# A change to a kernel

A Trainium2 kernel in raw Bass. Each change is traced through the code before it is run; then its result is given, and at the end why.

## The inputs

From the reference program:

~~~python
D_MODEL = 1024
BATCH = 1
SEQ = 1024
DEPTH = 2
GLA_HEADS = 4
GLA_DV = D_MODEL // 8
GLA_DK = GLA_DV // 2
GLA_LOWRANK = 16
GLA_TAU = 16.0
GLA_CHUNK = 64
DIFF_HEADS = 4
DIFF_DV = D_MODEL // 8
DIFF_DQK = DIFF_DV // 2
Q_BLOCK = 128
REL_BUCKETS = 32
REL_MAX_DIST = 128
MIX_WIDTH = GLA_HEADS * GLA_DV + DIFF_HEADS * DIFF_DV
D_FF = -(-8 * D_MODEL // (3 * 256)) * 256
RMS_EPS = 1e-6
IN_SIZES = [
    GLA_HEADS * GLA_DK,
    GLA_HEADS * GLA_DK,
    GLA_HEADS * GLA_DV,
    GLA_HEADS * GLA_DV,
    GLA_LOWRANK,
    DIFF_HEADS * 2 * DIFF_DQK,
    DIFF_HEADS * 2 * DIFF_DQK,
    DIFF_HEADS * DIFF_DV,
]
IN_WIDTH = sum(IN_SIZES)
IN_SPLITS = [int(s) for s in np.cumsum(IN_SIZES)[:-1]]
kernel_name = "hymba_gla_diffattn_t5bias_sandwich_adaln"
_drawn_inputs = setup_inputs
def setup_inputs(seed: int = 0) -> dict:
    key = jax.random.key(seed)
    ks = jax.random.split(key, 16)
    f32 = jnp.float32
    nrm = lambda k, shape, s: jax.random.normal(k, shape, f32) * s
    return {
        "x": nrm(ks[0], (BATCH, SEQ, D_MODEL), 1.0),
        "c": nrm(ks[1], (BATCH, D_MODEL), 1.0),
        "w_mod": nrm(ks[2], (DEPTH, D_MODEL, 6 * D_MODEL), 0.5 * D_MODEL ** -0.5),
        "b_mod": nrm(ks[3], (DEPTH, 6 * D_MODEL), 0.02),
        "norm_gains": 1.0 + nrm(ks[4], (DEPTH, 4, D_MODEL), 0.05),
        "w_in": nrm(ks[5], (DEPTH, D_MODEL, IN_WIDTH), D_MODEL ** -0.5),
        "w_gla_gate": nrm(ks[6], (DEPTH, GLA_LOWRANK, GLA_HEADS * GLA_DK), GLA_LOWRANK ** -0.5),
        "b_gla_gate": nrm(ks[7], (DEPTH, GLA_HEADS * GLA_DK), 0.1),
        "gla_norm": 1.0 + nrm(ks[8], (DEPTH, GLA_DV), 0.05),
        "diff_lambda": nrm(ks[9], (DEPTH, 4, DIFF_DQK), 0.1),
        "diff_norm": 1.0 + nrm(ks[10], (DEPTH, DIFF_DV), 0.05),
        "rel_bias": nrm(ks[11], (REL_BUCKETS, DIFF_HEADS), 0.5),
        "w_out": nrm(ks[12], (DEPTH, MIX_WIDTH, D_MODEL), MIX_WIDTH ** -0.5),
        "w_gate_up": nrm(ks[13], (DEPTH, D_MODEL, 2 * D_FF), D_MODEL ** -0.5),
        "w_down": nrm(ks[14], (DEPTH, D_FF, D_MODEL), D_FF ** -0.5),
    }
def setup_inputs(seed=0):
    import zlib
    import numpy as np
    out = dict(_drawn_inputs(seed))
    spreads = {}
    factors = {'b_gla_gate': 3.736, 'gla_norm': 4.142, 'diff_lambda': 4.811, 'diff_norm': 3.144}
    for name, (base, spread) in spreads.items():
        noise = np.random.default_rng([zlib.crc32(name.encode()), seed]).standard_normal(out[name].shape)
        drawn = base * np.exp(spread * noise) if base else spread * noise
        out[name] = __import__('jax').numpy.asarray(drawn.astype(out[name].dtype))
    for name, factor in factors.items():
        out[name] = (out[name] * factor).astype(out[name].dtype)
    return out
~~~

## The kernel

This version passes the check below. Parts that the changes do not touch are left out, as marked.

~~~python
import math
import numpy as np
import concourse.bass as bass
from concourse import mybir
from contextlib import ExitStack
F32 = mybir.dt.float32
F32R = mybir.dt.float32r
ACT = mybir.ActivationFunctionType
ALU = mybir.AluOpType
AX = mybir.AxisListType
D = 1024
S = 1024
L = 2
P = 128
KT = D // P
NT = S // P
HALF = 512
LOW = 16
# ... lines 19 to 22 left out
FF = -(-8 * D // (3 * 256)) * 256
JT = FF // P
# ... lines 25 to 33 left out
N_OUT = N_COL + 16
N_FF = N_OUT + KT
N_DOWN = N_FF + 2 * JT
GROUPS = ((0, 1, 2), (3, 4, 5), (6, 7))
DSTEPS = len(GROUPS) * JT
SLOTS = N_DOWN + DSTEPS
MODS = 6 * KT
SLOT = KT * P
assert SLOTS % 2 == 0 and N_DOWN % 2 == 0
# ... lines 43 to 45 left out
P_A, P_B, P_G = 0, 8, 16
P_GN, P_DN, P_LAM, P_BG, NPAR = 48, 49, 50, 51, 53
R_BM, R_GAIN, R_REST, NKEPT = 0, MODS, MODS + 4 * KT, MODS + 4 * KT + 5
MOD1 = 2 * KT
MOD2 = MODS - MOD1
MRING = 4
ACCS = MODS // KT
COLUMNS = (("gr", 0), ("gr", 1), ("gr", 2), ("gr", 3), ("q", 0), ("k", 0), ("v", 0), ("q", 1),
           ("k", 1), ("v", 1), ("q", 2), ("k", 2), ("v", 2), ("q", 3), ("k", 3), ("v", 3))
EARLY = 4
STEPS = (((3, 3), (3, 3), (0, 0), (0, 2), (3, 3), (3, 3), (2, 0), (0, 0)),
         ((0, 2), (3, 2), (3, 3), (3, 3), (3, 2), (3, 3), (3, 2), (3, 2)),
         ((0, 3), (3, 2), (3, 4), (3, 3), (4, 3), (3, 4), (3, 2), (4, 4)),
         ((0, 4), (4, 0), (0, 0), (0, 0), (0, 0), (0, 0), (0, 0), (0, 0)))
O_AT = (2, 3, 0, 4, 5, 1)
def steps_before(h, b, part):
    return EARLY + sum(sum(p) for hh in range(h) for p in STEPS[hh]) + sum(
        sum(p) for p in STEPS[h][:b]) + (STEPS[h][b][0] if part else 0)
def halves_ended(h, b):
    a = steps_before(h, b, 0)
    return range(a // 8, (a + sum(STEPS[h][b])) // 8)
Y_PAIR = ((0, 1, 2, 3, 0, 1, 0, 1), (0, 1, 2, 3, 0, 1, 2, 3))
T_PAIR = ((2, 2, 2, 0, 1, 0, 2, 3), (2, 2, 3, 2, 3, 2, 3, 2))
T_AFTER = ((2, 2, 2, 4, 5, 4, 6, 7), (2, 2, 3, 2, 3, 2, 3, 2))
VK = 4
C_ID, C_MASK, C_LAM = 0, P, 2 * P
NCONST = 2 * P + 2 * L
NROW = 2 * (KT * 4) + 2 * L
def layer_constants():
    c = np.zeros((P, NCONST), np.float32)
    j, q = np.arange(P)[:, None], np.arange(P)[None, :]
    c[:, C_ID:C_ID + P] = j == q
    c[:, C_MASK:C_MASK + P] = (j <= q) & (j // CH == q // CH)
    for l in range(L):
        lam = 0.8 - 0.6 * math.exp(-0.3 * l)
        c[:, C_LAM + 2 * l] = lam
        c[:, C_LAM + 2 * l + 1] = 1.0 - lam
    exact = BUCKETS // 2
    hot = np.zeros((BUCKETS + 1, 3 * P), np.float32)
    for at in range(3 * P - 1):
        d = 2 * P - 1 - at
        n = max(d, 0)
        b = n if n < exact else min(BUCKETS - 1, exact + int(
            np.float32(np.log(np.float32(n) / np.float32(exact)))
            / np.float32(math.log(MAX_DIST / exact)) * np.float32(BUCKETS - exact)))
        hot[b, at] += 1.0
# ... lines 92 to 95 left out
def build(nc, x, c, w_mod, b_mod, gains, w_in, w_gate, b_gate, gla_norm, lam_w, diff_norm,
          rel_bias, w_out, w_gu, w_down, consts, onehot, skew, gates, out):
    ctx = ExitStack()
    with ctx:
        floor = -(-nc.sbuf_base // 32) * 32
        where = {"top": floor}
        def sb(name, shape, dt=F32, over=None, skip=0):
            if over is None:
                at = where[name] = where["top"]
                where["top"] += -(-math.prod(shape[1:]) // 8) * 32
            else:
                at = where[over] + 4 * skip
            return nc.alloc_sbuf_tensor_at(name, shape, dt, offset=at)
        def sem(name):
            return ctx.enter_context(nc.semaphore(name))
        hT = sb("hT", [P, 2, KT, S], F32R)
        wsp = sb("wsp", [P, 2, 2, SLOT], F32R)
        raw = sb("raw", [P, 2, SLOT])
        F = sb("F", [P, JT * S])
        W = sb("W", [P, 5 * 1024])
        cst = sb("cst", [P, NCONST])
        ones = sb("ones", [P, P])
        kept = sb("kept", [P, L, NKEPT])
        cur = sb("cur", [P, NPAR])
        gaT = sb("gaT", [LOW, 2, S], F32R)
# ... lines 121 to 126 stand in the diff
        nmod = sb("nmod", [P, MODS])
        mhalf = sb("mhalf", [P, 32])
        st = sb("st", [P, 96])
        ast = sb("ast", [P, 56])
        ps = ctx.enter_context(nc.psum_tensor("ps", [P, 8, 512], F32))
        ident = cst[:, C_ID:C_ID + P]
        gmask = cst[:, C_MASK:C_MASK + P]
        Fq, Fgv, Fsr, Fgq, Fgk, Flg = 0, 8192, 12288, 16384, 18432, 20480
        Fk, Fv = (4096, 6144), (5120, 7168)
        Fp, Fat = 16384, 20480
        Fx, Fxn, Fv4, Fj = 0, 8192, 16384, 20480
        gb = W[:, 0:1024]
        xt = [W[:, 1024:2048], W[:, 2048:3072], W[:, 3072:4096]]
        acts = F.rearrange("p (k s) -> p k s", k=JT)
        def block4(k):
            return acts[:, k:k + 4, 0:2 * P]
        tmp = [[W[:, 4096:5120], F[:, 21504:22528]],
               [W[:, 4096:5120].rearrange("p (a n) -> p a n", a=8), acts[:, 0:8, 2 * P:3 * P]]]
        xn = [[F[:, 0:1024], F[:, 1024:2048]], [block4(0), block4(4)]]
# ... lines 146 to 156 left out
        def wdown(s, z):
# ... lines 158 to 160 left out
            return hT[:, z, k:k + 4, 6 * P:8 * P].rearrange("p a (b n) -> p a b n", b=2)
# ... lines 162 to 175 left out
        own_ring = [F[:, 4096 + SLOT * z:4096 + SLOT * (z + 1)] for z in range(MRING)]
        own_acc = [F[:, SLOT * z:SLOT * z + SLOT] for z in range(MOD2 // KT)]
        own_sum = [F[:, P * q:P * q + P] for q in range(MOD2)]
        next_ring = [F[:, (JT - MRING + z) * S:(JT - MRING + 1 + z) * S] for z in range(MRING)]
        next_acc = [W[:, 3072 + SLOT * z:3072 + SLOT * z + SLOT] for z in range(2)]
# ... lines 181 to 184 left out
        mod_first = ([F[:, 8192 + 2048 * z:10240 + 2048 * z] for z in range(6)]
                     + [W[:, 2432:4480], raw.rearrange("p r n -> p (r n)")])
# ... lines 187 to 190 left out
        s_raw = [sem("s_raw0"), sem("s_raw1")]
        s_rd = [sem("s_rd0"), sem("s_rd1"), sem("s_rd2")]
        s_hi, s_lo = sem("s_hi"), sem("s_lo")
        s_pe = sem("s_pe")
# ... lines 195 to 213 left out
        s_xn, s_tr, s_v, s_va = sem("s_xn"), sem("s_tr"), sem("s_v"), sem("s_va")
# ... lines 215 to 241 left out
        def raw_in(l, n):
            return l * (8 * N_DOWN) + 16 * (n // 2 + 1)
# ... lines 244 to 246 left out
        def raw_down(s, a, b):
# ... lines 248 to 250 left out
            return raw[:, r, :].rearrange("p (a b n) -> p a b n", a=a, b=b)
        def kn(a):
            return a.rearrange("p (k n) -> p k n", k=KT)
# ... lines 254 to 263 left out
        def evacuated(l, f, hf=1):
            return l * 24 + (f + 1 if f < NT else NT + 2 * (f - NT) + hf + 1)
# ... lines 266 to 275 left out
        def wait_y(eng, l, c, t):
            if c == 0 and t == 2:
                eng.wait_ge(s_pe, l * SLOTS + N_OUT + KT + CREDIT)
            elif c == 0:
                eng.wait_ge(s_y, l * 12 + (t + 1 if t < 2 else t))
            elif t in (2, 5, 7):
                eng.wait_ge(s_pe, l * SLOTS + N_DOWN + JT * (t // 3 + 1) + CREDIT)
            else:
                eng.wait_ge(s_y, l * 12 + 7 + t - t // 3 + 1)
        def down_step(l, s):
            return l * SLOTS + N_DOWN + s
# ... lines 287 to 296 left out
        def _(sp):
# ... lines 298 to 321 left out
            wgu = w_gu.rearrange("l (k p) c -> p l k c", p=P)
            wdn = w_down.rearrange("l (k p) c -> p l k c", p=P)
            sp.wait_ge(s_mfd, 1)
            for l in range(0, L):
                def load(g, r, dst, src):
                    sp.wait_ge(s_lo, g + 1)
                    apart(sp)
                    sp.dma_start(dst, src).then_inc(s_raw[r], 16)
                def columns(n, c0, w=P):
                    r = n % 2
                    load(l * SLOTS + n, r,
                         raw[:, r, 0:KT * w].rearrange("p (k n) -> p k n", k=KT),
                         win[:, l, :, bass.ds(c0, w)])
                def own_mods(share):
                    for q in share:
                        if q >= MRING:
                            sp.wait_ge(s_mod, q - MRING + 1)
                        c0 = MOD1 * P + q // KT * SLOT
                        sp.dma_start(own_ring[q % MRING], mods[:, l, q % KT, c0:c0 + SLOT]
# ... lines 341 to 344 left out
                columns(N_GA, C_GA, LOW)
                columns(N_GK0, C_GK)
                load(l * SLOTS + N_WG, 0, raw[0:LOW, 0, 0:256], w_gate[l])
                columns(N_GK1, C_GK + P)
                if l == 0:
                    sp.wait_ge(s_xn, 8)
                    own_mods(range(MRING))
                for n, c0 in ((N_GQ0, C_GQ), (N_GQ1, C_GQ + P)):
                    columns(n, c0)
                    own_mods(ring_after(n))
                for i in range(4):
                    n = N_GV + i
                    load(l * SLOTS + n, n % 2,
                         raw[:, n % 2, :].rearrange("p (k n) -> p k n", k=2),
                         win[:, l, 2 * i:2 * i + 2, C_GV:C_GV + 512])
                    own_mods(ring_after(n))
                for f in range(16):
                    n = N_COL + f
                    kind, h = COLUMNS[f]
                    columns(n, {"gr": C_GR, "q": C_DQ, "k": C_DK, "v": C_DV}[kind] + h * P)
                    own_mods(ring_after(n))
                for k in range(KT):
                    n = N_OUT + k
                    load(l * SLOTS + n, n % 2, raw[:, n % 2, :], wo[:, l, k, :])
                for j in range(JT):
                    for r in range(2):
                        n = N_FF + 2 * j + r
                        c0 = j * P + r * FF
                        load(l * SLOTS + n, r, kn(raw[:, r, :]), wgu[:, l, :, c0:c0 + P])
                    for q in range(4 * j, 4 * j + 4):
                        if l + 1 < L and q < MODS:
                            if q < MRING:
                                sp.wait_ge(s_xss, yj(l, 0, 7) + 1)
                            else:
                                sp.wait_ge(s_mod, next_mod(l, q - MRING))
                            c0 = q // KT * SLOT
                            sp.dma_start(next_ring[q % MRING], mods[:, l + 1, q % KT, c0:c0 + SLOT]
                                         ).then_inc(s_mn[q % MRING], 16)
                for s in range(DSTEPS):
                    sp.wait_ge(s_lo, l * SLOTS + N_DOWN + s + (1 if s < JT + 2 else 0))
                    apart(sp)
                    sp.dma_start(raw_down(s, 4, 2) if raw_of(s) == 2 else raw[:, raw_of(s), :],
                                 wdn[:, l, s % JT, :].rearrange("p (a b n) -> p a b n", a=4, b=2)
                                 if raw_of(s) == 2 else wdn[:, l, s % JT, :]
                                 ).then_inc(s_rd[raw_of(s)], 16)
        @block.gpsimd
        def _(pool):
            def load_x(src, pairs):
                for i in pairs:
                    apart(pool)
                    pool.dma_start(F[:, 2048 * i:2048 * i + 2048].rearrange("p (t d) -> p t d", t=2),
# ... lines 396 to 423 left out
            for l in range(0, L):
# ... lines 425 to 428 left out
                pool.wait_ge(s_pe, l * SLOTS + N_WG + 1 + CREDIT)
# ... lines 430 to 497 left out
        def _(act):
            def hi(l, n, np_=P, w=SLOT):
                r = n % 2
                act.wait_ge(s_raw[r], raw_in(l, n))
                act.wait_ge(s_pe, l * SLOTS + n + 1)
                nc.scalar.activation(wsp[0:np_, r, 0, 0:w], raw[0:np_, r, 0:w],
                                     ACT.Copy).then_inc(s_hi, 1)
            def hi_ff(l, i, q):
                n0 = N_FF + q + 2
                r = n0 % 2
                act.wait_ge(s_raw[r], l * (8 * N_DOWN) + i * 32 + 16 * (n0 // 2 + 1))
                act.wait_ge(s_pe, l * SLOTS + i * 4 + (n0 + 1))
                nc.scalar.activation(wsp[:, r, 0, :], raw[:, r, :], ACT.Copy).then_inc(s_hi, 1)
            def pair(r):
                return ps[:, 2 * r:2 * r + 2, :].rearrange("p a b -> p (a b)")
# ... lines 513 to 516 left out
            for l in range(0, L):
# ... lines 518 to 529 left out
                def turned_va(j, a, src, o):
# ... lines 531 to 535 left out
                    last.then_inc(s_va, 1)
                def norm_va(c, t):
# ... lines 538 to 540 left out
                    turned_va(j, P_A + 24 * (1 - c), pair(T_PAIR[1 - c][t]),
                              lambda k: col_tile(vt[c][t % 2], c, k))
                def norm_hi(c, t):
                    j = nj(l, c, t)
                    act.wait_ge(s_va, j + 1)
                    act.wait_ge(s_v, j + 1)
                    to = hT[:, 0, :, t * P:t * P + P]
# ... lines 548 to 550 left out
                    else:
                        src = kn(vt[c][t % 2])
                    nc.scalar.activation(to, src, ACT.Copy).then_inc(s_hh, 1)
                def as_junk(c, a):
                    return a.rearrange("p (a n) -> p a n", a=4) if c else a
                def y_square(c, t, prior, count):
                    act.wait_ge(prior, count)
                    wait_y(act, l, c, t)
                    nc.scalar.activation(junk[c], as_junk(c, pair(Y_PAIR[c][t])), ACT.Square,
# ... lines 560 to 567 left out
                def hT_hi(c0, t):
                    act.wait_ge(s_tr, l * 16 + c0 + t + 1)
                    if t == 0:
                        if c0 == 0:
                            act.wait_ge(s_par, l * 2 + 2)
                    if t >= 4:
                        act.wait_ge(s_hl, l * 16 + c0 + t - 3)
                    a = P_A + (24 if c0 else 0)
                    for k in range(VK, KT):
                        o = Fv4 + D * (t % 4) + P * k
                        last = nc.scalar.activation(F[:, o:o + P], pair(t % 4)[:, P * k:P * k + P],
                                                    ACT.Identity, scale=cur[:, a + k:a + k + 1],
                                                    bias=cur[:, a + KT + k:a + KT + k + 1])
                    last.then_inc(s_va, 1)
                    act.wait_ge(s_va, l * 16 + c0 + t + 1)
                    act.wait_ge(s_v, l * 16 + c0 + t + 1)
                    nc.scalar.activation(hT[:, 0, :, t * P:t * P + P],
                                         F[:, Fv4 + D * (t % 4):Fv4 + D * (t % 4) + D]
                                         .rearrange("p (k n) -> p k n", k=KT),
                                         ACT.Copy).then_inc(s_hh, 1)
                for t in range(NT if l == 0 else 0):
                    hT_hi(0, t)
                act.wait_ge(s_pe, l * SLOTS + 1 + CREDIT)
                hi(l, N_WG, LOW, 256)
                nc.scalar.activation(gaT[:, 0, :], pair(0)[0:LOW], ACT.Copy).then_inc(s_gah, 1)
                for n, dst in ((N_GK0, Fgk), (N_WG, None), (N_GK1, Fgk + S), (N_GQ0, Fgq),
                               (N_GQ1, Fgq + S)):
                    act.wait_ge(s_pe, l * SLOTS + n + 1 + CREDIT)
                    hi(l, n + 2)
                    if dst is not None:
                        b = {N_GK0: 1, N_GK1: 0, N_GQ0: 1, N_GQ1: 0}[n]
                        nc.scalar.activation(F[:, dst:dst + S], pair(b), ACT.Copy).then_inc(s_tev, 1)
# ... lines 600 to 630 left out
                def column_out(f):
                    act.wait_ge(s_pe, l * SLOTS + N_COL + f + 1 + CREDIT)
                    if l == 0 and f == NT // 2:
                        act.wait_ge(s_ma, 1)
                    nc.scalar.activation(column_to(f, 0, S), pair(f % 2), ACT.Copy,
                                         scale=column_scale(f)).then_inc(s_fe, 1)
                def half_out(f, hf):
                    if hf == 0:
# ... lines 639 to 641 left out
                    else:
                        act.wait_ge(s_pe, l * SLOTS + N_COL + f + 1 + CREDIT)
                        if COLUMNS[f][0] == "v":
                            act.wait_ge(s_vt, (l * HEADS + COLUMNS[f][1] - 1) * 2 + 2)
                    nc.scalar.activation(column_to(f, HALF * hf, HALF * hf + HALF), ps[:, hf, :],
                                         ACT.Copy, scale=column_scale(f)).then_inc(s_fe, 1)
# ... lines 648 to 666 left out
                def oT_hi(h):
                    act.wait_ge(s_pe, l * SLOTS + N_OUT + CREDIT)
                    if h < HEADS:
                        act.wait_ge(s_sr, l * 8 + 2 * h + 2)
                        nc.scalar.activation(hT[:, 0, h, :], F[:, Fsr + S * h:Fsr + S * h + S],
                                             ACT.Copy).then_inc(s_oh, 1)
                    else:
                        act.wait_ge(s_oT, l * HEADS + h - HEADS + 1)
                        nc.scalar.activation(hT[:, 0, h, :], pair(3), ACT.Copy,
# ... lines 676 to 678 left out
                def exps(h, b, m):
# ... lines 680 to 685 left out
                    nc.scalar.activation(F[:, at:at + n], pair(1 + m)[:, 0:n], ACT.Exp,
# ... lines 687 to 689 left out
                def hi_out(k):
                    n = N_OUT + k
                    act.wait_ge(s_raw[n % 2], raw_in(l, n))
# ... lines 693 to 702 left out
                    nc.scalar.activation(wres(k, 0), raw[:, n % 2, :], ACT.Copy).then_inc(s_hi, 1)
                def head(h):
                    u0, b0, g0 = counts(h)
                    def probs(b, g):
# ... lines 707 to 711 left out
                        nc.scalar.activation(F[:, o:o + w], turned_in(g, w), ACT.Copy
                                             ).then_inc(s_ate, 1)
                    for b in range(NT):
# ... lines 715 to 725 left out
                        for i in halves_ended(h, b):
                            f, hf = NT + i // 2, i % 2
                            half_out(f, hf)
                            if hf and f < 14:
# ... lines 730 to 737 left out
                def outs(h, b):
# ... lines 739 to 744 left out
                    nc.scalar.activation(F[:, Fq + h * S + b * DV:Fq + h * S + b * DV + DV],
                                         ps[:, 7, 0:DV], ACT.Copy).then_inc(s_on, 1)
# ... lines 747 to 765 left out
                norm_hi(0, 0)
                norm_va(0, 1)
                x_square(0, 3, s_yss, y0(3) + 1)
                norm_hi(0, 1)
                norm_va(0, 2)
                y_square(0, 4, s_xss, y0(3) + 1)
                norm_hi(0, 2)
                x_square(0, 4, s_yss, y0(4) + 1)
                norm_va(0, 3)
                norm_hi(0, 3)
                norm_va(0, 4)
                y_square(0, 5, s_xss, y0(4) + 1)
                norm_hi(0, 4)
                x_square(0, 5, s_yss, y0(5) + 1)
                hi(l, N_FF)
                hi(l, N_FF + 1)
                y_square(0, 6, s_xss, y0(5) + 1)
                norm_va(0, 5)
                norm_hi(0, 5)
                x_square(0, 6, s_yss, y0(6) + 1)
# ... lines 786 to 791 stand in the diff
                for q in range(2):
                    act.wait_ge(s_st[q], uses_after(l, 0, q))
                def hi_down(s):
                    act.wait_ge(s_rd[raw_of(s)], down_in(l, s))
                    before = s - 2 if s < 2 else -1 if s < 4 else s - 4
                    act.wait_ge(s_pe, down_step(l, before) + 1 + CREDIT)
                    nc.scalar.activation(wdown(s, 0), raw_down(s, 4, 2), ACT.Copy).then_inc(s_hi, 1)
                def hi_act(s):
                    g, k = s // JT, s % JT
                    act.wait_ge(s_f2, l * JT + k + 1 + CREDIT)
                    if s >= 2:
                        before = s - 4 if g == 2 and k >= 4 else s - 2
                        act.wait_ge(s_pe, down_step(l, before) + 1 + CREDIT)
                    c0 = P * GROUPS[g][0]
                    nc.scalar.activation(aslot(g, k, 0), acts[:, k, c0:c0 + P * len(GROUPS[g])],
                                         ACT.Copy).then_inc(s_ah, 1)
                for i in range(0, JT // 2):
# ... lines 809 to 815 stand in the diff
                            hi_act(1)
                            hi_down(0)
                        act.wait_ge(s_f2, l * JT + i * 2 + (jj + 1))
                        nc.scalar.activation(W[:, 1024 + 1024 * jj:2048 + 1024 * jj],
                                             pair(2 * jj), ACT.Silu).then_inc(s_f1, 1)
                        if i * 4 + 2 * jj + 2 < 2 * JT:
                            hi_ff(l, i, 2 * jj + 1)
                def feed(s):
                    if s + 2 < DSTEPS:
                        hi_act(s + 2)
                    if s + 4 < DSTEPS:
                        hi_down(s + 4)
                    elif l + 1 < L and s + 4 >= DSTEPS + 2:
                        n = s + 2 - DSTEPS
                        hi(l + 1, n, P, KT * LOW if n == 0 else SLOT)
                def y1(t):
                    return yj(l, 1, t)
                for s in range(1, 4):
                    hi_down(s)
                for g in range(3):
# ... lines 836 to 869 left out
        def _(dve):
            v = nc.vector
            def pair(r):
                return ps[:, 2 * r:2 * r + 2, :].rearrange("p a b -> p (a b)")
            def lo(l, n, np_=P, w=SLOT):
                r = n % 2
                dve.wait_ge(s_hi, l * SLOTS + n + 1)
                v.tensor_tensor(wsp[0:np_, r, 1, 0:w], raw[0:np_, r, 0:w],
                                wsp[0:np_, r, 0, 0:w].bitcast(F32), ALU.subtract).then_inc(s_lo, 1)
            dve.sem_inc(s_lo, CREDIT)
            dve.sem_inc(s_pe, CREDIT)
# ... lines 881 to 907 left out
            for l in range(L):
# ... lines 909 to 911 left out
                v.scalar_tensor_tensor(kept[:, l, o + P_LAM:o + P_LAM + 1],
                                       ast[:, 4 + 2 * l + 1:4 + 2 * l + 2],
                                       cst[:, C_LAM + 2 * l:C_LAM + 2 * l + 1],
                                       ast[:, 4 + 2 * l:4 + 2 * l + 1], ALU.subtract, ALU.subtract)
# ... lines 916 to 940 left out
            for l in range(0, L):
                v.tensor_copy(cur[:, P_GN:NPAR], kept[:, l, R_REST:NKEPT]).then_inc(s_cur, 1)
                if l == 0:
                    lo(l, 0, P, KT * LOW)
                    lo(l, 1)
# ... lines 946 to 954 left out
                def hT_v(c0, t):
                    dve.wait_ge(s_tr, l * 16 + c0 + t + 1)
                    a = P_A + (24 if c0 else 0)
                    for k in range(VK):
                        o = Fv4 + D * (t % 4) + P * k
                        last = v.tensor_scalar(F[:, o:o + P], pair(t % 4)[:, P * k:P * k + P],
                                               cur[:, a + k:a + k + 1], cur[:, a + KT + k:a + KT + k + 1],
                                               ALU.mult, ALU.add)
                    last.then_inc(s_v, 1)
                def hT_lo(c0, t):
                    dve.wait_ge(s_hh, l * 16 + c0 + t + 1)
                    v.tensor_tensor(hT[:, 1, :, t * P:t * P + P],
                                    kn(F[:, Fv4 + D * (t % 4):Fv4 + D * (t % 4) + D]),
                                    hT[:, 0, :, t * P:t * P + P].bitcast(F32),
                                    ALU.subtract).then_inc(s_hl, 1)
                def norm_out(c0):
                    for t in range(NT + 1):
                        if t < NT:
                            hT_v(c0, t)
                        if t:
                            hT_lo(c0, t - 1)
# ... lines 976 to 982 left out
                def lo_sums(m):
                    lo(l, m)
# ... lines 985 to 988 left out
                lo(l, N_WG, LOW, 256)
                dve.wait_ge(s_gah, l + 1)
                v.tensor_tensor(gaT[:, 1, :], pair(0)[0:LOW], gaT[:, 0, :].bitcast(F32),
                                ALU.subtract).then_inc(s_gal, 1)
# ... lines 993 to 1003 left out
                v.scalar_tensor_tensor(F[:, Flg:Flg + 2048], F[:, Flg:Flg + 2048], 0.0,
                                       W[:, 0:2048], ALU.min, ALU.subtract).then_inc(s_lg, 1)
# ... lines 1006 to 1011 left out
                def gla_gates(t):
# ... lines 1013 to 1022 left out
                    for p in range(2):
                        o = Flg + p * S + t * P
                        Cp = F[:, o:o + P].rearrange("p (e n) -> p e n", e=2)
                        last = v.tensor_tensor(
                            Wd[:, p * P:p * P + P].rearrange("p (e n) -> p e n", e=2), Cp,
                            Cp[:, :, CH - 1:CH].to_broadcast([P, 2, CH]), ALU.subtract)
# ... lines 1029 to 1082 left out
                for t in range(NT):
                    if t < NT - 1:
                        dve.wait_ge(s_nt, l * 7 + t + 1)
                    else:
                        dve.wait_ge(s_pe, l * SLOTS + N_GV + 4 + CREDIT)
# ... lines 1088 to 1094 left out
                def values_out(h, g):
                    dve.wait_ge(s_vt, (l * HEADS + h) * 2 + g + 1)
                    o = Fv[h % 2] + HALF * g
                    v.tensor_copy(F[:, o:o + HALF], ps[:, g, :]).then_inc(s_ve, 1)
                def gated(h):
                    dve.wait_ge(s_gr, l * HEADS + h + 1)
                    for g in range(2):
                        dve.wait_ge(s_of, l * 8 + 2 * h + g + 1)
                        o = F[:, Fsr + S * h + HALF * g:Fsr + S * h + HALF * g + HALF]
                        v.scalar_tensor_tensor(o, ps[:, g, :], cur[:, P_GN:P_GN + 1], o,
                                               ALU.mult, ALU.mult).then_inc(s_sr, 1)
                def oT_lo(h):
                    dve.wait_ge(s_oh, l * 8 + h + 1)
                    if h < HEADS:
                        v.tensor_tensor(hT[:, 1, h, :], F[:, Fsr + S * h:Fsr + S * h + S],
                                        hT[:, 0, h, :].bitcast(F32), ALU.subtract).then_inc(s_ol, 1)
                    else:
                        v.scalar_tensor_tensor(hT[:, 1, h, :], pair(3), cur[:, P_DN:P_DN + 1],
                                               hT[:, 0, h, :].bitcast(F32), ALU.mult,
                                               ALU.subtract).then_inc(s_ol, 1)
                def maxes(h, b, m):
# ... lines 1116 to 1118 left out
                    near = pair(1 + m)[:, n - w:n]
# ... lines 1120 to 1122 left out
                    v.tensor_reduce(ast[:, A_NM + 2 * b + m:A_NM + 2 * b + m + 1],
                                    pair(1 + m)[:, 0:n], AX.X, ALU.max, negate=True
# ... lines 1125 to 1162 left out
                def lo_out(k):
                    n = N_OUT + k
                    dve.wait_ge(s_hi, l * SLOTS + n + 1)
                    v.tensor_tensor(wres(k, 1), raw[:, n % 2, :], wres(k, 0).bitcast(F32),
                                    ALU.subtract).then_inc(s_lo, 1)
                def head(h):
                    for b in range(NT):
# ... lines 1170 to 1187 left out
                        for i in halves_ended(h, b):
                            f = NT + i // 2
                            if i % 2 and f < 14:
                                lo(l, N_COL + f + 2)
# ... lines 1192 to 1219 left out
                def y_mul(c, t):
# ... lines 1221 to 1224 left out
                    v.scalar_tensor_tensor(tmp[c][t % 2], as8(c, t, pair(Y_PAIR[c][t])),
# ... lines 1226 to 1246 left out
                def norm_v(c, t):
# ... lines 1248 to 1252 left out
                    src = pair(T_PAIR[1 - c][t])
# ... lines 1254 to 1257 left out
                    last.then_inc(s_v, 1)
                def norm_lo(c, t):
                    dve.wait_ge(s_hh, nj(l, c, t) + 1)
                    to, top = hT[:, 1, :, t * P:t * P + P], hT[:, 0, :, t * P:t * P + P].bitcast(F32)
# ... lines 1262 to 1265 left out
                    else:
                        src = kn(vt[c][t % 2])
                    v.tensor_tensor(to, src, top, ALU.subtract).then_inc(s_hl, 1)
# ... lines 1269 to 1301 left out
                x_scale(0, 4)
                norm_lo(0, 3)
                norm_v(0, 4)
                y_mean(0, 5)
                norm_lo(0, 4)
                y_mul(0, 5)
                y_sum(0, 5)
                x_mean(0, 5)
                lo(l, N_FF)
                x_scale(0, 5)
                lo(l, N_FF + 1)
                y_mean(0, 6)
                norm_v(0, 5)
                y_mul(0, 6)
                norm_lo(0, 5)
                y_sum(0, 6)
                x_mean(0, 6)
                y_mean(0, 7)
                x_scale(0, 6)
                y_mul(0, 7)
# ... lines 1322 to 1327 stand in the diff
                norm_lo(0, 7)
                dve.wait_ge(s_st[2], uses_after(l, 0, 2))
                def lo_down(s):
                    dve.wait_ge(s_hi, down_step(l, s) + 1)
                    v.tensor_tensor(wdown(s, 1), raw_down(s, 4, 2), wdown(s, 0).bitcast(F32), ALU.subtract).then_inc(s_lo, 1)
                def lo_act(s):
                    g, k = s // JT, s % JT
                    c0 = P * GROUPS[g][0]
                    dve.wait_ge(s_ah, l * DSTEPS + s + 1)
                    v.tensor_tensor(aslot(g, k, 1), acts[:, k, c0:c0 + P * len(GROUPS[g])],
# ... lines 1338 to 1344 stand in the diff
                            v.tensor_tensor(nmod[:, KT * z:KT * z + KT], ps[:, 3, 0:KT],
                                            kept[:, l + 1, R_BM + KT * z:R_BM + KT * z + KT],
                                            ALU.add).then_inc(s_modv, 1)
                        lo(l, N_FF + 2 * j + 3)
                    else:
                        lo_act(0)
                        lo_act(1)
                        lo_down(0)
                    dve.wait_ge(s_f1, l * JT + j + 1)
                    dve.wait_ge(s_pe, l * SLOTS + N_FF + 2 * j + 2 + CREDIT)
                    v.tensor_tensor(F[:, j * 1024:j * 1024 + 1024],
                                    W[:, 1024 + 1024 * (j % 2):2048 + 1024 * (j % 2)],
                                    pair(2 * (j % 2) + 1), ALU.mult).then_inc(s_f2, 1)
                    for q in range(4 * j, 4 * j + 4):
                        if l + 1 < L and q < MODS:
                            z = q // KT
                            if z > 1 and q % KT == 0:
                                dve.wait_ge(s_ma, 1 + l * ACCS + z - 1)
                            dve.wait_ge(s_mn[q % MRING], 16 * (q // MRING + 1))
# ... lines 1364 to 1373 left out
                def feed(s):
# ... lines 1375 to 1378 left out
                    elif l + 1 < L and s + 4 >= DSTEPS + 2:
                        n = s + 2 - DSTEPS
                        lo(l + 1, n, P, KT * LOW if n == 0 else SLOT)
# ... lines 1382 to 1424 left out
        def _(pe):
            mm = nc.tensor.matmul
            def pair(r):
                return ps[:, 2 * r:2 * r + 2, :].rearrange("p a b -> p (a b)")
            def three(o, a, b, start, stop):
                mm(o, a(0), b(0), start=start, stop=False)
                mm(o, a(0), b(1), start=False, stop=False)
                return mm(o, a(1), b(0), start=False, stop=stop)
# ... lines 1433 to 1452 left out
            for l in range(0, L):
                def split(n):
                    pe.wait_ge(s_lo, l * SLOTS + n + 1 + CREDIT)
                def norm_tr(t):
                    pe.wait_ge(s_xn, t + 1)
                    if t >= 4:
                        pe.wait_ge(s_v, t - 3)
                        pe.wait_ge(s_va, t - 3)
                    for k in range(KT):
                        o = Fxn + D * t + P * k
                        last = nc.tensor.transpose(pair(t % 4)[:, P * k:P * k + P], F[:, o:o + P], ident)
                    last.then_inc(s_tr, 1)
                def turn(c, t, l=l):
                    j, p = nj(l, c, t), T_PAIR[1 - c][t]
                    pe.wait_ge(s_xn, j + 1)
                    t_before = [u for u in range(t) if T_PAIR[1 - c][u] == p]
                    if t_before:
                        pe.wait_ge(s_v, nj(l, c, t_before[-1]) + 1)
                        pe.wait_ge(s_va, nj(l, c, t_before[-1]) + 1)
                    pe.wait_ge(s_yu, 1 + yj(l, c, T_AFTER[1 - c][t]) + 1)
                    for k in range(KT):
                        last = nc.tensor.transpose(pair(p)[:, P * k:P * k + P],
# ... lines 1475 to 1479 left out
                def columns(n_parity, b, halves=(0, 1), w=P, m=P, ks=range(KT)):
                    r = n_parity
                    for hf in halves:
                        for k in ks:
                            last = three(pair(b)[0:m, HALF * hf:HALF * hf + HALF],
                                         lambda z: wsp[:, r, z, k * w:k * w + w],
                                         lambda z: hT[:, z, k, HALF * hf:HALF * hf + HALF],
                                         k == 0, k == KT - 1)
                    return last
                j = nj(l - 1, 1, 0)
                pe.wait_ge(s_hl, j + 4)
                pe.wait_ge(s_v, j + 6)
                pe.wait_ge(s_va, j + 6)
                split(N_GA)
                columns(0, 0, (0,), w=LOW, m=LOW)
                split(N_GK0)
                columns(1, 1, (0,), ks=range(0, 4))
                if l:
                    turn(1, 6, l - 1)
                columns(1, 1, (0,), ks=range(4, KT))
# ... lines 1500 to 1502 left out
                columns(0, 0, (1,), w=LOW, m=LOW).then_inc(s_pe, 1)
                columns(1, 1, (1,)).then_inc(s_pe, 1)
                split(N_WG)
                pe.wait_ge(s_gal, l + 1)
                for i in range(4):
                    p, hf = i // 2, i % 2
                    last = three(ps[:, 4 + i, :], lambda z: wsp[0:LOW, 0, z, p * P:p * P + P],
                                 lambda z: gaT[:, z, hf * HALF:hf * HALF + HALF], True, True)
                last.then_inc(s_pe, 1)
                split(N_GK1)
                columns(1, 0).then_inc(s_pe, 1)
                split(N_GQ0)
                pe.wait_ge(s_tev, l * 4 + 1)
                columns(0, 1).then_inc(s_pe, 1)
                split(N_GQ1)
                pe.wait_ge(s_tev, l * 4 + 2)
                columns(1, 0).then_inc(s_pe, 1)
                def rows(n0, free):
                    for i in range(4):
                        n = n0 + i
                        split(n)
                        for t in (2, 3, 4, 5, 6, 7, 0, 1) if i == 0 else range(NT):
                            if i == 0:
                                free(t)
                            for kk in range(2):
                                k = 2 * i + kk
                                last = three(ps[:, t, :], lambda z: hT[:, z, k, t * P:t * P + P],
# ... lines 1530 to 1533 left out
                        last.then_inc(s_pe, 1)
# ... lines 1535 to 1542 left out
                def fill(a, b):
                    for s in range(a, b):
                        f, hf, k = s // 16, s // 8 % 2, s % 8
                        late, n = f >= NT, N_COL + f
                        bank = hf if late else 2 * (f % 2) + hf
                        if s % 16 == 0:
                            split(n)
                        if k == 0:
# ... lines 1551 to 1554 left out
                            elif f in (8, 10, 13):
                                pe.wait_ge(s_ve, (l * HEADS + {8: 0, 10: 1, 13: 2}[f]) * 2 + hf + 1)
                            elif f == 9:
                                pe.wait_ge(s_sr, l * 8 + 2 + hf + 1)
                            else:
                                pe.wait_ge(s_fe, evacuated(l, f - 1, hf))
                        last = three(ps[:, bank, :],
                                     lambda z: wsp[:, n % 2, z, k * P:k * P + P],
                                     lambda z: hT[:, z, k, HALF * hf:HALF * hf + HALF],
# ... lines 1564 to 1566 left out
                        if s % 16 == 15:
                            last.then_inc(s_pe, 1)
# ... lines 1569 to 1636 left out
                def scores(h, b):
# ... lines 1638 to 1641 left out
                    for c0 in range(0, n, 512):
                        w = min(512, n - c0)
                        for m in range(2):
                            rows = slice(DK * m, DK * m + DK)
                            last = mm(pair(1 + m)[:, c0:c0 + w],
                                      F[rows, Fq + h * S + b * P:Fq + h * S + b * P + P],
                                      F[rows, Fk[h % 2] + c0:Fk[h % 2] + c0 + w],
                                      start=True, stop=True)
                            if c0 + w == n:
# ... lines 1651 to 1675 left out
                def to_features_d(h):
# ... lines 1677 to 1682 left out
                    for t in range(NT):
                        o = Fq + S * h + DV * t
                        last = nc.tensor.transpose(pair(3)[:, t * P:t * P + P], F[:, o:o + DV], ident)
                    last.then_inc(s_oT, 1)
                def y_mms(c, t, stat, wgt, ks, k_end):
                    p = Y_PAIR[c][t]
                    for k in ks:
                        for z, zz in ((0, 0), (0, 1), (1, 0)):
                            for h in range(2):
                                last = mm(pair(p)[:, 512 * h:512 * h + 512], stat(z, k), wgt(zz, k, h),
# ... lines 1693 to 1695 left out
                def out_tile(t, ks):
                    if ks[0] == 0 and t >= 3:
# ... lines 1698 to 1701 left out
                    return y_mms(0, t, lambda z, k: hT[:, z, k, t * P:t * P + P],
                                 lambda zz, k, h: wres(k, zz)[:, 512 * h:512 * h + 512], ks, KT - 1)
                def out_first(k):
                    split(N_OUT + k)
# ... lines 1706 to 1748 left out
                for k in range(KT):
                    split(N_OUT + k)
                    pe.wait_ge(s_ol, 1 + l * 8 + k + 1)
                    for t in GROUPS[0][1 if k < 2 else 0:]:
                        last = out_tile(t, (k,))
                        if k == KT - 1 and t < 2:
                            last.then_inc(s_y, 1)
                    last.then_inc(s_pe, 1)
                    if k < HEADS:
                        to_features_d(k)
                low, high = range(0, 4), range(4, KT)
                out_tile(3, range(KT)).then_inc(s_y, 1)
                turn(0, 0)
                out_tile(4, low)
                turn(0, 1)
                out_tile(4, high).then_inc(s_y, 1)
                turn(0, 2)
                out_tile(5, low)
                turn(0, 3)
                out_tile(5, high).then_inc(s_y, 1)
                turn(0, 4)
                out_tile(6, range(KT)).then_inc(s_y, 1)
                out_tile(7, low)
# ... lines 1772 to 1777 stand in the diff
                split(N_FF)
# ... lines 1779 to 1787 stand in the diff
                for i in range(1, JT):
                    pe.wait_ge(s_f2, l * JT + i + 1)
                    for r in range(2):
                        z = (i - 3) // 2
                        if r and l + 1 < L and i % 2 and 0 <= z < ACCS:
                            pe.wait_ge(s_f2, l * JT + i + CREDIT)
                            pe.wait_ge(s_mod, next_mod(l, KT * z + KT - 1))
                            for q in range(KT):
                                last = mm(ps[:, 3, q:q + 1], next_acc[z % 2][:, q * P:q * P + P],
                                          ones[:, 0:1], start=True, stop=True)
                            last.then_inc(s_ma, 1)
# ... lines 1799 to 1805 stand in the diff
                    pe.wait_ge(s_al, 1 + l * DSTEPS + s + 1)
                    for t in GROUPS[g]:
                        if k == 0:
                            if t < 2:
                                pe.wait_ge(s_f2, l * JT + JT - 1 + CREDIT)
                            elif t < 4:
                                pe.wait_ge(s_f2, l * JT + JT + CREDIT)
                            elif t == 6 and l + 1 < L:
                                pe.wait_ge(s_v, nj(l, 1, 2) + 1)
                                pe.wait_ge(s_va, nj(l, 1, 2) + 1)
                            elif t == 6:
                                pe.wait_ge(s_yu, 1 + yj(l, 1, 2) + 1)
                            else:
                                pe.wait_ge(s_yu, 1 + yj(l, 1, {4: 0, 5: 1, 7: 3}[t]) + 1)
                        i = t - GROUPS[g][0]
                        last = y_mms(1, t, lambda z, k: aslot(g, k, z)[:, i * P:i * P + P],
                                     lambda zz, k, h: hT[:, zz, 4 * (s % 4 - 2) + 2 * h:
                                                         4 * (s % 4 - 2) + 2 * h + 2, 6 * P:8 * P]
                                     if s % 4 >= 2 else wsp[:, s % 4, zz, 512 * h:512 * h + 512],
                                     (k,), JT - 1)
                        if k == JT - 1 and t not in (2, 5, 7):
                            last.then_inc(s_y, 1)
                    last.then_inc(s_pe, 1)
# ... lines 1829 to 1852 left out
~~~

## The check

Each version is built for the chip and then run in the instruction-level simulator with its race detector on. The run must end, and the outputs must be finite and agree with the reference within bounds. A version can fail by a data race, a semaphore race, a deadlock, NaN or inf, wrong values, a read of memory that it has not written, or a refusal by the build. The simulator fills memory that was never written with NaN and refuses most reads of bytes that still belong to an earlier tile.

## Change 1, to the kernel above

~~~diff
--- before.py
+++ after.py
@@ -121,6 +121,7 @@
         asp = sb("asp", [P, 2 * S], F32R, over="gaT")
         vtmp = sb("vtmp", [P, S], over="gaT")
         bias = sb("bias", [P, HEADS * NEAR], over="gaT", skip=S)
+        ws3 = sb("ws3", [P, 2, SLOT], F32R, over="gaT")
         wo_a = sb("wo_a", [P, 6, 2, SLOT], F32R, over="F", skip=4096)
         wo_b = sb("wo_b", [P, 2, 2, SLOT], F32R, over="F", skip=16384)
         cond = sb("cond", [P, KT])
@@ -786,6 +787,8 @@
                 y_square(0, 7, s_xss, y0(6) + 1)
                 norm_va(0, 6)
                 norm_hi(0, 6)
+                act.wait_ge(s_raw[0], raw_in(l, N_FF + 2))
+                nc.scalar.activation(ws3[:, 0, :], raw[:, 0, :], ACT.Copy).then_inc(s_hi, 1)
                 x_square(0, 7, s_yss, y0(7) + 1)
                 norm_va(0, 7)
                 norm_hi(0, 7)
@@ -809,7 +812,7 @@
                     for jj in range(2):
                         if i * 2 + jj < JT - 1:
                             act.wait_ge(s_pe, l * SLOTS + i * 4 + (N_FF + 2 * jj + 1 + CREDIT))
-                        if i * 4 + 2 * jj + 2 < 2 * JT:
+                        if 2 < i * 4 + 2 * jj + 2 < 2 * JT:
                             hi_ff(l, i, 2 * jj)
                         if i * 2 + jj == JT - 1:
                             hi_act(0)
@@ -1322,6 +1325,9 @@
                 norm_v(0, 6)
                 y_sum(0, 7)
                 norm_lo(0, 6)
+                dve.wait_ge(s_hi, l * SLOTS + N_FF + 3)
+                v.tensor_tensor(ws3[:, 1, :], raw[:, 0, :], ws3[:, 0, :].bitcast(F32),
+                                ALU.subtract).then_inc(s_lo, 1)
                 x_mean(0, 7)
                 x_scale(0, 7)
                 norm_v(0, 7)
@@ -1338,7 +1344,8 @@
                                     aslot(g, k, 0).bitcast(F32), ALU.subtract).then_inc(s_al, 1)
                 for j in range(JT):
                     if j + 1 < JT:
-                        lo(l, N_FF + 2 * j + 2)
+                        if j:
+                            lo(l, N_FF + 2 * j + 2)
                         if l + 1 < L and j % 2 and 3 <= j < 3 + 2 * ACCS:
                             z = (j - 3) // 2
                             dve.wait_ge(s_ma, 1 + l * ACCS + z + 1)
@@ -1772,6 +1779,14 @@
                 turn(0, 5)
                 out_tile(7, high).then_inc(s_y, 1)
                 turn(0, 6)
+                def third(halves, ks):
+                    for hf in halves:
+                        for k in ks:
+                            last = three(pair(2)[:, HALF * hf:HALF * hf + HALF],
+                                         lambda z: ws3[:, z, k * P:k * P + P],
+                                         lambda z: hT[:, z, k, HALF * hf:HALF * hf + HALF],
+                                         k == 0, k == KT - 1)
+                    return last
                 j = nj(l, 0, 0)
                 pe.wait_ge(s_hl, j + 4)
                 pe.wait_ge(s_yu, 1 + yj(l, 0, 6) + 1)
@@ -1779,9 +1794,13 @@
                 columns(0, 0, (0,))
                 pe.wait_ge(s_yu, 1 + yj(l, 0, 7) + 1)
                 split(N_FF + 1)
-                columns(1, 1, (0,), ks=range(0, 4))
+                columns(1, 1, (0,))
+                split(N_FF + 2)
+                pe.wait_ge(s_v, j + 7)
+                pe.wait_ge(s_va, j + 7)
+                third((0,), range(0, 1))
                 turn(0, 7)
-                columns(1, 1, (0,), ks=range(4, KT))
+                third((0,), range(1, KT))
                 pe.wait_ge(s_hl, j + 8)
                 columns(0, 0, (1,)).then_inc(s_pe, 1)
                 columns(1, 1, (1,)).then_inc(s_pe, 1)
@@ -1799,7 +1818,10 @@
                         elif r and l + 1 < L and i % 2 == 0 and 0 <= z < ACCS:
                             pe.wait_ge(s_modv, 2 + l * ACCS + z + 1)
                         split(N_FF + 2 * i + r)
-                        columns(r, 2 * (i % 2) + r).then_inc(s_pe, 1)
+                        if i == 1 and r == 0:
+                            third((1,), range(KT)).then_inc(s_pe, 1)
+                        else:
+                            columns(r, 2 * (i % 2) + r).then_inc(s_pe, 1)
                 for s in range(DSTEPS):
                     g, k = s // JT, s % JT
                     split(N_DOWN + s)
~~~

### Trace

1. The hunks, in order.
 - Allocation: `ws3`, `[P, 2, SLOT]` F32R, laid over `gaT`. It covers 8 KiB per partition from gaT's start.
 - Act, after `norm_hi(0, 6)`: waits `s_raw[0]`, copies `raw[:, 0, :]` to `ws3[:, 0, :]`, increments `s_hi`.
 - Act, FF loop: the guard `2 < i * 4 + 2 * jj + 2` skips `hi_ff(l, 0, 0)`.
 - DVE, after `norm_lo(0, 6)`: waits `s_hi`, writes `ws3[:, 1, :]`, increments `s_lo`.
 - DVE, FF loop: `lo(l, N_FF + 2)` is skipped at j = 0.
 - PE: defines `third`, which accumulates into `pair(2)`, banks 4 and 5.
 - PE: `columns(1, 1, (0,))` becomes whole; `split(N_FF + 2)`, waits on `s_v` and `s_va` at j + 7, and `third((0,), range(0, 1))` precede `turn(0, 7)`; the rest of third's first half follows it.
 - PE, FF loop: at i = 1, r = 0, `third((1,), range(KT))` replaces `columns(0, 2)`.

2. Index of the third slot. N_FF has N_DOWN's parity, since N_DOWN = N_FF + 2*JT is asserted even, so N_FF is even. Slot N_FF + 2 therefore has r = 0, which is `raw[:, 0, :]` and `s_raw[0]`. The old `hi_ff(l, 0, 0)` used n0 = N_FF + 2 and waited `l*8*N_DOWN + 16*(n0//2 + 1)`; `raw_in(l, N_FF + 2)` gives the same number.

3. Is the count on `s_hi` kept? Act's order is `hi(N_FF)`, `hi(N_FF + 1)`, then the ws3 copy, then FF loop i = 0: jj = 0 skips, and `hi_ff(l, 0, 1)` does N_FF + 3. Slot order is unbroken, one increment each. DVE waits `l*SLOTS + N_FF + 3`, which is the `n + 1` of n = N_FF + 2. On `s_lo`: `lo(N_FF)`, `lo(N_FF + 1)`, ws3 low, then j = 0 does `lo(N_FF + 3)`. Both totals agree.

4. Does the load of N_FF + 2 arrive early enough? SP's `load(l*SLOTS + n, ...)` waits `s_lo >= l*SLOTS + n + 1`. With CREDIT added at the start (CREDIT's value is in left-out lines), `lo(n)` raises `s_lo` to `l*SLOTS + n + 1 + CREDIT`, as `split` states. The two-slot raw ring needs lo(n - 2) done before load n, which fits CREDIT = 2: load N_FF + 2 needs `s_lo` = N_FF + 3, reached after `lo(N_FF)`. `lo(N_FF)` runs before `x_scale(0, 5)` on DVE, well before the new step. Load N_FF + 4 needs the ws3 low part, so raw 0 is not overwritten before both reads.

5. What did the skipped `hi_ff` wait on? `s_pe >= l*SLOTS + n0 + 1`, with the same CREDIT meaning slot n0 - 2 = N_FF was consumed, guarding wsp slot 0. ws3 is not wsp, so that wait is unneeded there. The next user of wsp slot 0 is N_FF + 4, `hi_ff(l, 1, 0)`: n0 = N_FF + 2, waiting `l*SLOTS + 4 + N_FF + 3`, which under CREDIT = 2 means slots through N_FF + 4 - 2 are consumed, that is third's increment. That is later than needed for wsp 0, and harmless if no cycle forms.

6. Cycle at that wait? third's second half at i = 1 is PE's first work after `columns(1, 1, (1,))` and `pe.wait_ge(s_f2, l*JT + 2)`. With CREDIT 2, that wait needs no finished DVE multiply of this layer's j = 0 if s_f2 is credited likewise: 2 - 2 = 0. Other users, `s_f2 >= l*JT + k + 1 + CREDIT` in `hi_act`, confirm the credit. Act i = 0, jj = 0 waits `s_pe >= N_FF + 1 + CREDIT`, given after slot N_FF + 0; the Silu follows. No loop.

7. Slot order on `s_pe`: `columns(0, 0, (1,))`, `columns(1, 1, (1,))`, then third's `then_inc` at i = 1, r = 0. One each, in order. The FF loop's `split(N_FF + 2)` repeats and passes.

8. Whose bytes does ws3 take? `gaT` is `[LOW, 2, S]`, 2048 floats, 8 KiB; ws3 is 2*1024 floats, the same 8 KiB. `asp` fills the same extent. `vtmp` is the first 4 KiB, `bias` the second 4 KiB from skip S, HEADS*NEAR floats. Is `bias` needed by the next layer after ws3 overwrites it? gaT itself spans 8 KiB on partitions 0-15 and is written each layer by `gaT[:, 0, :]` and `gaT[:, 1, :]`, so bias is clobbered there each layer and must be rebuilt per layer. `asp` is an all-partition tenant too, which the passing code uses in each layer's down projection presumably.

9. Are vtmp and bias dead when ws3 is written? bias is read in the attention heads (score masking), vtmp in value transposition. Act reaches ws3 after `norm_hi(0, 6)`, which waits `s_va` and `s_v` for tile 6, so PE's `turn(0, 6)`, after all the output projection. The projection needs `s_ol` for every head, hence every attention read by DVE or Act and the PE transposes before it. The attention outputs flow through these, so ordering holds transitively.

10. When is asp next written? `aslot` is partly left out; its use of asp is not printed. `hi_act(0)` and `hi_act(1)` run at i*2 + jj = JT - 1 after `s_pe >= ... + 1 + CREDIT` style waits on earlier FF slots, long past third. `hi_act` s = 0 waits `s_f2 >= l*JT + 1 + CREDIT`, the multiply j = 0 only, but Act's own earlier program waits on `s_pe` for FF slots near 2*JT, after third's increment at N_FF + 2. Ordered.

11. Next-layer gaT writes follow the whole down projection. And layer 1's bias: rebuilt by pool or another engine after `s_pe >= N_WG + 1`, the wait printed in gpsimd `pool.wait_ge(s_pe, l * SLOTS + N_WG + 1 + CREDIT)`, which is consistent with a per-layer rebuild after gaT's last read.

12. PSUM banks: `pair(2)` is banks 4, 5; third's first half uses bank 4. T_PAIR[1] (c = 0) = (2, 2, 3, 2, 3, 2, 3, 2): `turn(0, 7)` uses pair 2! third writes bank 4, k = 0, before `turn(0, 7)`, and the rest after. `turn` transposes all eight 128-column blocks over both banks 4 and 5. Would that destroy third's k = 0 partial sum? T_PAIR index: `turn(c, t)` uses `T_PAIR[1 - c][t]`, so c = 0 uses T_PAIR[1][7] = 2. pair 2 covers `ps[:, 4:6, :]`. The destination of the transposes, printed, is `pair(p)[:, P * k:P * k + P]`; k = 0..3 fall in bank 4, columns 0-511.

13. Follow it. third's first half, k = 0, runs three matmuls into bank 4, columns 0-511, the first with start. Then `turn(0, 7)` overwrites those columns with transposed tile 7. Then k = 1..7 accumulate with start=False onto that. The output would be tile-7 values plus seven of eight products, or an overwrite without the k = 0 product. Is T_PAIR really consulted this way on DVE? `src = pair(T_PAIR[1 - c][t])` in `norm_v`, and on Act `norm_va` prints `pair(T_PAIR[1 - c][t])` too. So tile 7 goes through pair 2.

14. Before blaming values, check ordering on the same banks. After `turn(0, 7)` increments, DVE `norm_v(0, 7)` and Act `norm_va(0, 7)` read pair 2. PE's next instructions are `third((0,), range(1, KT))`, writing bank 4 at once; the waits before on `s_v`, `s_va` go no further than j + 7, met by tiles 0..6. Nothing waits for tile 7's reads (j + 8). The next PE wait, `s_hl >= j + 8`, comes after these 21 matmuls.

15. Is there an unseen wait inside `turn`? Its omitted tail is the transpose operands and the increment; the reads of tile 7 can only follow turn's own increment, so a wait for them there is implausible, while `third` itself has none. So bank 4 is written by PE while DVE (k 0..3, `VK = 4`) reads it. The Trainium skill's PSUM page says two engines on one bank and quadrant at once is a collision that hardware neither stalls nor arbitrates.

16. Could `range(0, 1)` before the turn be deliberate, with pair 2 free? The wait at j + 7 covers tile 6 (pair 3) and tile 5 (pair 2), so bank 4 is free only until `turn(0, 7)` claims it again. The suspicion stands.

17. Operand legality: matmuls take F32R from `ws3` and `hT`; Act and DVE writes to ws3 mirror those to wsp. The read of hT tiles 0-3 is covered by `s_hl >= j + 4`. Nothing further.

18. Ranking. The k = 0 sum lost to `turn(0, 7)` is certain, giving wrong gate values for 512 columns; the unordered write of bank 4 against DVE's read of tile 7 is also certain from the lack of any wait and is met first, while the instructions run under the race detector. The forecast is a data race on PSUM bank 4.

Verdict before the run: it fails with a data race (chance of passing: 4 in 100).

### Result

The version deadlocked.

~~~text
DeadlockException: Deadlock detected!
simulate(): machine quiescent with 9 timeline(s) still parked — deadlock:
  Core 0: ACT waits for SP, SP waits for ACT.
  Core 0: ACT is stuck at I-2399 (Activation, kernel.py:791): s_raw0 (Sem104) is 288 and must be >= 304. SP I-273 (DMACopy, kernel.py:330) would add 16, but comes 5 instructions after I-264, where SP is stuck; 59 more instructions would add to it.
  Core 0: SP is stuck at I-264 (DMACopy, kernel.py:382): s_xss (Sem158) is 7 and must be >= 8. ACT I-2402 (Activation, kernel.py:566) would add 1, but comes 2 instructions after I-2399, where ACT is stuck; 16 more instructions would add to it.
  Core 0: PL is stuck at I-1228 (TensorTensor, kernel.py:404): s_xms (Sem159) is 7 and must be >= 8. DVE I-5885 (TensorScalarPtr, kernel.py:1240) would add 1, but comes 1 instruction after I-5883, where DVE is stuck; 16 more instructions would add to it.
  Core 0: DVE is stuck at I-5883 (TensorTensor, kernel.py:1329): s_hi (Sem109) is 36 and must be >= 37. ACT I-2399 (Activation, kernel.py:791) would add 1, but ACT is stuck at it; 251 more instructions would add to it.
  Core 0: PE is stuck at I-11208 (EventSemaphore, just before kernel.py:1437): s_lo (Sem110) is 38 and must be >= 39. DVE I-5883 (TensorTensor, kernel.py:1329) would add 1, but DVE is stuck at it; 251 more instructions would add to it.
~~~

## Trying a fix

ACT waits for `s_raw0` = 304 = 16 * 19, the `raw_in` count of slot 36 in layer 0, so `N_FF` is 34. SP meets that load only at j = 1. At j = 0, after loads 34 and 35, it enters the q loop and waits for `s_xss` >= 8 before the first `next_ring` DMA. `x_square(0, 7)` supplies the eighth count, but the change put the `ws3` copy in front of it. The copy's `s_raw[0]` wait closes the circle; DVE's `s_hi` wait for 37 and PE's `s_lo` wait for 39 follow from it. The repair tried here issues load 36 before that q loop: its own `s_lo` wait for 37 already holds at 38. This keeps the early split. Steps 12 to 14 found a second slip: `turn(0, 7)` lands in `third`'s pair 2, so it needs pair 3.

~~~diff
--- before.py
+++ after.py
@@ -66,6 +66,6 @@
     return range(a // 8, (a + sum(STEPS[h][b])) // 8)
 Y_PAIR = ((0, 1, 2, 3, 0, 1, 0, 1), (0, 1, 2, 3, 0, 1, 2, 3))
-T_PAIR = ((2, 2, 2, 0, 1, 0, 2, 3), (2, 2, 3, 2, 3, 2, 3, 2))
-T_AFTER = ((2, 2, 2, 4, 5, 4, 6, 7), (2, 2, 3, 2, 3, 2, 3, 2))
+T_PAIR = ((2, 2, 2, 0, 1, 0, 2, 3), (2, 2, 3, 2, 3, 2, 3, 3))
+T_AFTER = ((2, 2, 2, 4, 5, 4, 6, 7), (2, 2, 3, 2, 3, 2, 3, 3))
 VK = 4
 C_ID, C_MASK, C_LAM = 0, P, 2 * P
@@ -369,7 +369,7 @@
                     load(l * SLOTS + n, n % 2, raw[:, n % 2, :], wo[:, l, k, :])
                 for j in range(JT):
-                    for r in range(2):
-                        n = N_FF + 2 * j + r
-                        c0 = j * P + r * FF
+                    for m in range(2 * j + (j == 1), 2 * j + 2 + (j == 0)):
+                        n, r = N_FF + m, m % 2
+                        c0 = m // 2 * P + r * FF
                         load(l * SLOTS + n, r, kn(raw[:, r, :]), wgu[:, l, :, c0:c0 + P])
                     for q in range(4 * j, 4 * j + 4):
~~~

Load 36 now needs only `lo(N_FF)`, so ACT reaches `x_square(0, 7)` and SP's wait ends. Slot order and totals stay the same. With tile 7 in pair 3, `turn` waits for tile 6's readers, bank 4 keeps `third`'s partial sum, and `s_hl` >= j + 8 frees pair 3 before its FF use. The remaining risk is a left-out line: a tenant of `ws3`'s bytes still live, or a wait that assumes the old pair. Chance of passing: 83 in 100.

The patched version passed the check.

The run confirms that the circle is gone. The load hunk was not run without the table hunk, so no run shows the second fault. The patch cures both faults by the code and keeps the whole change. Tile 7's wait for tile 6's readers adds no order, since the change's waits at j + 7 already stand before `turn(0, 7)`. The patched version was not run on a chip.

## Why change 1 failed

The deciding rule, from the code, is that each engine passes its waits in its own program order. Before the change the copy of this slot was `hi_ff(l, 0, 0)` in the FF loop, after `x_square(0, 7, ...)`, so SP's ring wait was met without it.

The second fault is judged from the code, as no run reached it. PSUM columns that hold an open sum must take no write from outside the sum until it ends, and PE must not write a bank and quadrant while another engine still reads there. Before the change PE wrote nothing to pair 2 between `turn(0, 7)` and `pe.wait_ge(s_hl, j + 8)`.

A chip would hang too: the Trainium skill's page on debugging hangs names an unsatisfiable set of semaphore waits as a cause.

The trace in hindsight. Step 4 went wrong. "Does the load of N_FF + 2 arrive early enough?" was closed on the load's own `s_lo` wait, assuming that SP had reached that load. The wait that stood before it in SP's queue was not looked at. Step 6's "No loop" looked only at the FF loop.

Steps 12 to 15 hold by the code: `T_PAIR[1][7]` is 2, so `turn(0, 7)` writes banks 4 and 5 inside third's open sum. The failing run did not reach this: PE is parked before the first `third`, so step 18's "met first" is false. The patched version lacks this fault. It moves tile 7 to pair 3, where tile 6 was, and the waits at j + 7 cover tile 6's reads.

Step 5 named the wrong call: slot N_FF + 4 is `hi_ff(l, 0, 2)`, waiting for N_FF + 5; `hi_ff(l, 1, 0)` serves N_FF + 6.

To carry over. When a copy of loaded data moves earlier on one engine, walk the loading queue up to that load and check that no wait on the way needs an increment which now comes only after the copy, whether the copying engine issues it or an engine that itself waits for the copy.
